# A change to a kernel

A Trainium2 kernel in raw Bass. Each change is traced through the code before it is run; then its result is given, and at the end why.

## The inputs

From the reference program:

~~~python
D_MODEL = 2048
BATCH = 1
SEQ = 256
DEPTH = 1
HEAD_DIM = 128
MIX_WIDTH = D_MODEL
A_WIDTH = MIX_WIDTH // 2
B_WIDTH = MIX_WIDTH - A_WIDTH
A_HEADS = A_WIDTH // HEAD_DIM
B_SUB_DIM = HEAD_DIM // 2
B_HEADS = B_WIDTH // (2 * B_SUB_DIM)
B_VDIM = 2 * B_SUB_DIM
IN_WIDTH = 3 * A_WIDTH + 3 * B_WIDTH
D_FF = 5632
ROPE_THETA = 500000.0
ROPE_FRACTION = 4
DILATED_PATTERNS = ((128, 1), (512, 4), (2048, 16))
Q_BLOCK = 128
EPS = 1e-6
kernel_name = "hybrid_dilated_diff_macaron_block"
_drawn_inputs = setup_inputs
def setup_inputs(seed: int = 0) -> dict:
    key = jax.random.key(seed)
    ks = jax.random.split(key, 20)
    f32 = jnp.float32
    def nrm(k, shape, scale):
        return jax.random.normal(k, shape, f32) * scale
    def gain(k, shape):
        return 1.0 + 0.02 * jax.random.normal(k, shape, f32)
    return {
        "x": jax.random.normal(ks[0], (BATCH, SEQ, D_MODEL), f32),
        "ffn1_norm": gain(ks[1], (DEPTH, D_MODEL)),
        "ffn1_w_in": nrm(ks[2], (DEPTH, D_MODEL, 2 * D_FF), D_MODEL ** -0.5),
        "ffn1_w_out": nrm(ks[3], (DEPTH, D_FF, D_MODEL), D_FF ** -0.5),
        "mix_norm": gain(ks[4], (DEPTH, D_MODEL)),
        "w_in": nrm(ks[5], (DEPTH, D_MODEL, IN_WIDTH), D_MODEL ** -0.5),
        "a_q_norm": gain(ks[6], (DEPTH, HEAD_DIM)),
        "a_k_norm": gain(ks[7], (DEPTH, HEAD_DIM)),
        "b_q_norm": gain(ks[8], (DEPTH, B_SUB_DIM)),
        "b_k_norm": gain(ks[9], (DEPTH, B_SUB_DIM)),
        "lambda_q1": nrm(ks[10], (DEPTH, B_SUB_DIM), 0.1),
        "lambda_k1": nrm(ks[11], (DEPTH, B_SUB_DIM), 0.1),
        "lambda_q2": nrm(ks[12], (DEPTH, B_SUB_DIM), 0.1),
        "lambda_k2": nrm(ks[13], (DEPTH, B_SUB_DIM), 0.1),
        "a_out_norm": gain(ks[14], (DEPTH, HEAD_DIM)),
        "b_out_norm": gain(ks[15], (DEPTH, B_VDIM)),
        "w_out": nrm(ks[16], (DEPTH, MIX_WIDTH, D_MODEL), MIX_WIDTH ** -0.5),
        "ffn2_norm": gain(ks[17], (DEPTH, D_MODEL)),
        "ffn2_w_in": nrm(ks[18], (DEPTH, D_MODEL, 2 * D_FF), D_MODEL ** -0.5),
        "ffn2_w_out": nrm(ks[19], (DEPTH, D_FF, D_MODEL), D_FF ** -0.5),
    }
def setup_inputs(seed=0):
    import zlib
    import numpy as np
    out = dict(_drawn_inputs(seed))
    spreads = {}
    factors = {'ffn1_norm': 4.724,
     'a_q_norm': 5.378,
     'a_k_norm': 5.477,
     'b_q_norm': 6.316,
     'b_k_norm': 5.483,
     'lambda_q1': 200.0,
     'a_out_norm': 99.676,
     'b_out_norm': 123.568,
     'ffn2_norm': 26.12,
     'lambda_q2': 59.568,
     'lambda_k2': 26.12}
    for name, (base, spread) in spreads.items():
        noise = np.random.default_rng([zlib.crc32(name.encode()), seed]).standard_normal(out[name].shape)
        drawn = base * np.exp(spread * noise) if base else spread * noise
        out[name] = __import__('jax').numpy.asarray(drawn.astype(out[name].dtype))
    for name, factor in factors.items():
        out[name] = (out[name] * factor).astype(out[name].dtype)
    return out
~~~

## The kernel

This version passes the check below. Parts that the changes do not touch are left out, as marked.

~~~python
from contextlib import ExitStack
import numpy as np
import concourse.bass as bass
from concourse import mybir
ALU = mybir.AluOpType
ACT = mybir.ActivationFunctionType
F32 = mybir.dt.float32
F32R = mybir.dt.float32r
I32 = mybir.dt.int32
AX_X = mybir.AxisListType.X
P = 128
SEQ = 256
# ... lines 13 to 17 left out
NC = 512
# ... lines 19 to 58 left out
Q1, Q2, X1, Q5, X2, Q3, Q6, Q7, X3, X4, X5, Q4, X6, X7, X8 = range(15)
# ... lines 60 to 116 left out
N_ROPE = 2 * TT * 16 + 2 * TT * 8
N_CONST = P + TT * SEQ + N_ROPE
def hybrid_layer_kernel(nc, x, ffn1_norm, ffn1_w_in, ffn1_w_out, mix_norm, w_in, a_q_norm, a_k_norm, b_q_norm,
                        b_k_norm, lambda_q1, lambda_k1, lambda_q2, lambda_k2, a_out_norm, b_out_norm, w_out,
                        ffn2_norm, ffn2_w_in, ffn2_w_out, consts, out):
# ... lines 122 to 125 left out
    with ExitStack() as ctx:
        def sb(name, shape, dt=F32, stack=ctx):
            return stack.enter_context(nc.sbuf_tensor(name, shape, dt))
        def sem(name):
            return ctx.enter_context(nc.semaphore(name))
        cst = sb("cst", [P, P + N_ROPE])
# ... lines 132 to 138 left out
        h_lo = sb("h_lo", [P, KD, SEQ], F32R)
        w_raw = sb("w_raw", [P, RAW, KT, NC])
        w_hi = sb("w_hi", [P, RING, UK, NC], F32R)
        w_lo = sb("w_lo", [P, RING, UK, NC], F32R)
        gains = sb("gains", [P, 4 * HD + 2 * SUB])
        dump = sb("dump", [P, NC], mybir.dt.bfloat16)
        sumsq = sb("sumsq", [P, TT, 4])
        rstd = sb("rstd", [P, TT])
        lam = sb("lam", [P, 4])
        root = sb("root", [P, 88])
        gain_col = sb("gain_col", [P, 4])
        half_rstd = sb("half_rstd", [P, TT])
        with ExitStack() as hidden:
            act_hi = sb("act_hi", [P, KF, SEQ], F32R, hidden)
            act_lo = sb("act_lo", [P, KF, SEQ], F32R, hidden)
        with ExitStack() as sums:
            b_11 = sb("b_11", [P, KS, NC], F32, sums)
            s_hi = sb("s_hi", [P, 4, KS, P], F32R, sums)
            b_21 = sb("b_21", [P, KS, NC], F32, sums)
            b_22 = sb("b_22", [P, KS, NC], F32, sums)
            b_12 = sb("b_12", [P, KS, NC], F32, sums)
            t_1 = sb("t_1", [P, KS, NC], F32, sums)
            act_raw = sb("act_raw", [P, IN_LOOPS * KT, SEQ], F32, sums)
        s_raw = t_1[:, :, :].rearrange("p k (f s) -> p f k s", s=P)
        t_raw = rows[:, 0, :, :]
        s_out_raw = rows[:, 1, :, :].rearrange("p t (f k s) -> p (t f) k s", k=UK, s=P)
        s_out_rows = rows[:, 1, :, :].rearrange("p t (f s) -> p (t f) s", s=UK * P)
        with ExitStack() as attention:
            mix_hi = sb("mix_hi", [P, KD, SEQ], F32R, attention)
            mix_lo = sb("mix_lo", [P, KD, SEQ], F32R, attention)
            qkv = sb("qkv", [P, 2, 3, TT, NC], F32, attention)
            squares = sb("squares", [P, TT, NC], F32, attention)
            rot = sb("rot", [P, 4, P], F32, attention)
            masked = sb("masked", [P, TT, SEQ], F32, attention)
            mask = sb("mask", [P, TT, SEQ], F32, attention)
            probs = sb("probs", [P, 2, TT, SEQ], F32, attention)
            weights = sb("weights", [P, TT, SEQ], F32, attention)
            qk_t = sb("qk_t", [P, 2, SEQ], F32, attention)
            w_t = sb("w_t", [P, TT, SEQ], F32, attention)
            head_sq = sb("head_sq", [P, TT, HD], F32, attention)
            head_ss = sb("head_ss", [P, TT * HEADS_C], F32, attention)
            head_rstd = sb("head_rstd", [P, TT * HEADS_C], F32, attention)
            lam_in = sb("lam_in", [P, 4, SUB], F32, attention)
            turns_a = sb("turns_a", [P, 2, 4, TT, HD // 8], F32, attention)
            turns_b = sb("turns_b", [P, 2, 4, TT, SUB // 8], F32, attention)
            lam_prod = sb("lam_prod", [P, 2, SUB], F32, attention)
            qk_ss = sb("qk_ss", [P, TT * 8], F32, attention)
            qk_rstd = sb("qk_rstd", [P, TT * 8], F32, attention)
            row_max = sb("row_max", [P, 4], F32, attention)
            neg_max = sb("neg_max", [P, 4], F32, attention)
            row_sum = sb("row_sum", [P, 4], F32, attention)
            row_inv = sb("row_inv", [P, 2, 4], F32, attention)
            neg_lam_inv = sb("neg_lam_inv", [P, 2], F32, attention)
            norm_col = sb("norm_col", [P, KD], F32, attention)
            norm_in = sb("norm_in", [KD, P], F32, attention)
        acc = [ctx.enter_context(nc.psum_tensor(f"acc{i}", [P, TT, NC], F32)) for i in range(2)]
        turn = [ctx.enter_context(nc.psum_tensor(f"turn{i}", [P, TT * NC], F32)) for i in range(2)]
        turn4 = [t[:, :].rearrange("p (k s) -> p k s", s=SEQ) for t in turn]
        qk_turn = turn[0][:, 0:NC].rearrange("p (a s) -> p a s", s=SEQ)
        head_acc = turn[0][:, 0:TT * HD].rearrange("p (t d) -> p t d", d=HD)
        w_turn = turn[0][:, NC:2 * NC].rearrange("p (a s) -> p a s", s=SEQ)
        score = turn[1][:, :].rearrange("p (c t s) -> p c t s", t=TT, s=SEQ)
        partial = [turn[1][:, i * NC:(i + 1) * NC] for i in range(2)]
        product = {1: partial[0], 5: partial[1], 6: turn[0][:, 0:NC], 7: turn[0][:, NC:2 * NC]}
        banks = acc + [turn[1][:, :].rearrange("p (t n) -> p t n", n=NC)]
        ident = cst[:, 0:P]
        at = P
        rope = []
        for half in (16, 8):
            table = cst[:, at:at + 2 * TT * half].rearrange("p (f t r) -> p f t r", f=2, t=TT)
            rope.append((table[:, 0], table[:, 1]))
            at += 2 * TT * half
        g_aq, g_ak, g_ao, g_bo = (gains[:, HD * i:HD * (i + 1)] for i in range(4))
        g_bq, g_bk = (gains[:, 4 * HD + SUB * i:4 * HD + SUB * (i + 1)] for i in range(2))
        x_landed = [sem(f"x_landed{c}") for c in range(4)]
        x_half_landed = sem("x_half_landed")
        w_half_landed = sem("w_half_landed")
        norm_landed = sem("norm_landed")
        norm_turned = sem("norm_turned")
        norm_ready = sem("norm_ready")
# ... lines 219 to 225 stand in the diff
        raw_landed = [sem(f"raw_landed{i}") for i in range(RAW)]
        hi_ready = sem("hi_ready")
        lo_ready = sem("lo_ready")
        units_used = sem("units_used")
        bank_free = [sem(f"bank_free{i}") for i in range(3)]
        rows_ready = sem("rows_ready")
        rows_turned = sem("rows_turned")
        turn_hi = sem("turn_hi")
        turn_split = sem("turn_split")
        x_squared = sem("x_squared")
        dve_chain = sem("dve_chain")
        pool_chain = sem("pool_chain")
        rstd_ready = sem("rstd_ready")
        block_landed = [sem(f"block_landed{i}") for i in range(4)]
        act_hi_ready = sem("act_hi_ready")
        act_ready = sem("act_ready")
        s_raw_ready = sem("s_raw_ready")
        s_hi_ready = sem("s_hi_ready")
        s_ready = sem("s_ready")
        sum_ready = sem("sum_ready")
        partial_copied = sem("partial_copied")
        partial_added = sem("partial_added")
        m1_copied = sem("m1_copied")
        u_added = sem("u_added")
        x_added = sem("x_added")
        up_ready = sem("up_ready")
        gated = sem("gated")
        lam_sums = sem("lam_sums")
        lam_exps = sem("lam_exps")
        qk_squared = sem("qk_squared")
        qk_summed = sem("qk_summed")
        qk_scaled = sem("qk_scaled")
        qk_normed = sem("qk_normed")
        col_ready = sem("col_ready")
        qk_turned = sem("qk_turned")
        qk_t_ready = sem("qk_t_ready")
        scored = sem("scored")
        max_ready = sem("max_ready")
        probs_ready = sem("probs_ready")
        weights_ready = sem("weights_ready")
        w_turned = sem("w_turned")
        w_t_ready = sem("w_t_ready")
        head_done = sem("head_done")
        head_moved = sem("head_moved")
        head_copied = sem("head_copied")
        stored = sem("stored")
        first_half = sem("first_half")
        last_rows = sem("last_rows")
        def place(stage, q):
            if stage == PROJ:
                return PROJ_BANK[q], PROJ_BANK[:q].count(PROJ_BANK[q])
            return q % 2, q // 2
        def wait_read(eng, stage, q):
            b, before = place(stage, q)
            eng.wait_ge(bank_free[b], READS[stage][b] + before + 1)
        def splits(n):
            loops = sum(max(0, min(n, ROWS[r] + FFN_ITERS) - ROWS[r]) for r in (R_FFN1, R_FFN2))
            return n - loops
        def in_raw(piece):
            if piece < B11:
                return w_raw[:, piece, :, :]
            return {B11: b_11, B12: b_12, B21: b_21, B22: b_22, T1: t_1}[piece][:, :, :]
        def paired(i, half):
            return lambda per, first=0: i * (2 * per) + (half * per + first)
        def turned_at(s):
            u, phase = divmod(s, 3)
            return phase == 2 and (u == HEADS or u % HEADS_C == 1 and u > 1)
        def unit_k(parts, v):
            k0, count = sum(parts[:v // 2]), parts[v // 2]
            return (k0 + UK, count - UK) if v % 2 else (k0, UK)
        def tail():
            return [(SEG * (GROUPS - 1) + i, sum(TAIL[:i]), count) for i, count in enumerate(TAIL)]
        xg_at = [1, 0, 1, 0]
        block = ctx.enter_context(nc.Block())
        @block.sync
        def _(sp):
            def load(src, col, k0, count, slot, freed=None):
                if freed is not None:
                    sp.wait_ge(lo_ready, freed)
                sp.dma_start(w_raw[:, slot % RAW, 0:count, :],
                             src[:, k0:k0 + count, bass.ds(col, NC)]).then_inc(raw_landed[slot % RAW], 16)
# ... lines 307 to 379 left out
            sp.dma_start(cst[:, P:P + N_ROPE], consts[:, P + TT * SEQ:N_CONST]).then_inc(const_landed, 16)
# ... lines 381 to 394 left out
            for g in range(GROUPS):
# ... lines 396 to 402 left out
                if g == 0:
                    sp.wait_ge(units_used, UNIT[QKV])
                    sp.dma_start(mask[:, :, :], consts[:, P:P + TT * SEQ]
# ... lines 406 to 421 left out
        def _(pe):
            def unit(u, k0, count, lhs, bank, first, last, halves=False):
                pe.wait_ge(lo_ready, u + 1)
                slot = u % RING
                for kk in range(count):
                    for t in range(TT):
# ... lines 428 to 431 left out
                        mm = nc.tensor.matmul(o, lo, w_hi[:, slot, kk, :], start=False,
                                              stop=last[t] and kk == count - 1)
                        if halves and kk == count - 1 and t == 0:
                            mm.then_inc(first_half, 1)
                mm.then_inc(units_used, 1)
            def chunk(parts, u0, vs, lhs, bank, split=None):
                for v in vs:
                    if split is not None and v % 2 == 0:
                        pe.wait_ge(turn_split, splits(split + v // 2 + 1))
                    k0, count = unit_k(parts, v)
                    unit(u0 + v, k0, count, lhs, bank, (v == 0,) * TT, (v == 2 * len(parts) - 1,) * TT)
# ... lines 443 to 445 left out
            def turn_rows(r, buf, split, pair=None, copied=None):
# ... lines 447 to 452 left out
                for k in range(4):
                    for t in range(TT):
                        mm = nc.tensor.transpose(turn4[pair][:, k, t * P:(t + 1) * P],
                                                 rows[:, buf, t, k * P:(k + 1) * P], ident)
                mm.then_inc(rows_turned, 1)
            def turn_x(c, pair, ks):
                for k in ks:
                    for t in range(TT):
                        at = c * NC + k * P
                        mm = nc.tensor.transpose(turn4[pair][:, k, t * P:(t + 1) * P], x_sb[:, t, at:at + P], ident)
# ... lines 463 to 620 left out
            def ffn(s_in, s_out, r0, n, final):
                hidden_first(s_in, r0)
                with pe.Fori(0, IN_PAIRS) as i:
                    for half in range(2):
                        hidden(s_in, i, half, r0, n)
                down(s_out, r0, n, not final)
            def turn_qk(u):
                g, n = divmod(u, HEADS_C)
                pe.wait_ge(qk_normed, 2 * g + 2)
                if u >= 2:
                    pe.wait_ge(head_copied, u - 1)
                for a in range(2):
                    for t in range(TT):
                        mm = nc.tensor.transpose(qk_turn[:, a, t * P:(t + 1) * P],
                                                 qkv[:, g % 2, a, t, n * HD:(n + 1) * HD], ident)
                mm.then_inc(qk_turned, 1)
            def scores(u):
                pe.wait_ge(qk_t_ready, u + 1)
                if u:
                    pe.wait_ge(probs_ready, u)
                subs = 2 if u < B_HEADS else 1
                width = HD // subs
                for c in range(subs):
                    part = slice(c * width, (c + 1) * width)
                    for t in range(TT):
                        mm = nc.tensor.matmul(score[:, c, t, :], qk_t[part, 0, t * P:(t + 1) * P],
                                              qk_t[part, 1, :], start=True, stop=True)
                mm.then_inc(scored, 1)
            def turn_weights(u):
                pe.wait_ge(weights_ready, u + 1)
                src = weights if u < B_HEADS else probs[:, 0]
                for kt in range(TT):
                    for t in range(TT):
                        mm = nc.tensor.transpose(w_turn[:, kt, t * P:(t + 1) * P],
                                                 src[:, t, kt * P:(kt + 1) * P], ident)
                mm.then_inc(w_turned, 1)
            def values(u):
                g, n = divmod(u, HEADS_C)
                pe.wait_ge(w_t_ready, u + 1)
                wait_read(pe, QKV, 3 * g + 2)
                if u + 1 < HEADS:
                    pe.wait_ge(qk_t_ready, u + 2)
                for t in range(TT):
                    for kt in range(TT):
                        mm = nc.tensor.matmul(head_acc[:, t, :], w_t[:, kt, t * P:(t + 1) * P],
                                              qkv[:, g % 2, 2, kt, n * HD:(n + 1) * HD],
                                              start=kt == 0, stop=kt == TT - 1)
                mm.then_inc(head_done, 1)
            def attention_step(s):
                u, phase = divmod(s, 3)
                if phase == 0:
                    if u % HEADS_C == 2 and u > 2:
                        pe.wait_ge(turn_split, splits(ROWS[R_MIX] + u // HEADS_C))
                    if 1 <= u <= HEADS:
                        turn_weights(u - 1)
                    if u < HEADS:
                        turn_qk(u)
                if phase == 1:
                    if 1 <= u <= HEADS:
                        values(u - 1)
                    if u < HEADS:
                        scores(u)
                if turned_at(s):
                    g = u // HEADS_C - 1
                    pe.wait_ge(head_copied, u)
                    pe.wait_ge(rows_ready, ROWS[R_MIX] + g + 1 - UNREADY)
                    for k in range(4):
                        for t in range(TT):
                            mm = nc.tensor.transpose(turn4[0][:, k, t * P:(t + 1) * P],
                                                     rows[:, g % 2, t, k * P:(k + 1) * P], ident)
                    mm.then_inc(rows_turned, 1)
            def project(n):
                c, j = PROJ_ORDER[n // 2]
                v = 2 * j + n % 2
                bank, before = place(PROJ, c)
                if v == 0 and bank < 2:
                    bank_wait(PROJ, bank, before)
                elif v == 0:
                    pe.wait_ge(max_ready, HEADS)
                if v % 2 == 0:
# ... lines 701 to 713 stand in the diff
                    q = 3 * g + j // 4
                    if j % 4 == 0:
                        bank_wait(QKV, q % 2, q // 2)
                    chunk(PARTS_D, UNIT[QKV] + 8 * q, range(2 * (j % 4), 2 * (j % 4) + 2), h, q % 2,
                          ROWS[R_NORMX] if q == 0 else None)
                    if g == 0 and j == 1:
                        turn_rows(ROWS[R_NORMX] + 3, xg_at[3], splits(ROWS[R_NORMX] + 2))
                    if g:
                        attention_step(SEG * (g - 1) + j)
            for s, n, count in tail():
                for m in range(count):
                    project(n + m)
                attention_step(s)
            for n in range(sum(TAIL), 2 * len(PROJ_ORDER)):
                project(n)
                if n in XG_TURN:
                    c = XG_TURN[n]
                    turn_rows(ROWS[R_NORM2] + c, xg_at[c], splits(ROWS[R_NORM2] + c), 0)
            ffn(IN2, OUT2, ROWS[R_FFN2], 1, True)
        @block.scalar
        def _(act):
            def split_hi(stage, first, last, parts):
                for v in range(first, last):
                    u = UNIT[stage] + v
                    count = unit_k(parts, v % (2 * len(parts)))[1]
                    slot = v // 2 % RAW
                    act.wait_ge(raw_landed[slot], (LANDED[stage][slot] + v // 2 // RAW + 1) * 16)
                    if u >= RING:
                        act.wait_ge(units_used, u - RING + 1)
                    k0 = v % 2 * UK
                    nc.scalar.activation(w_hi[:, u % RING, 0:count, :], w_raw[:, slot, k0:k0 + count, :],
                                         ACT.Copy).then_inc(hi_ready, 1)
            def split_in_hi(s_in, i, half, n, first, last):
                at = paired(i, half)
                for v in range(first, last):
                    later, w = divmod(v, IN_UNITS)
                    piece, k0 = IN_RAW[w]
                    if w in SUM_OF:
                        act.wait_ge(sum_ready, at(4, SUMS * n + SUM_OF[w]))
                    elif piece < B11:
                        act.wait_ge(raw_landed[piece], at(16, (LANDED[s_in][piece] + later + 3) * 16))
                    else:
                        act.wait_ge(block_landed[piece - B11], at(16, (IN_LOOPS * n + 1) * 16))
                    act.wait_ge(units_used, at(IN_UNITS, UNIT[s_in] + IN_FIRST + v - RING + 1))
                    slot = (UNIT[s_in] + IN_FIRST + half * IN_UNITS + v) % RING
                    nc.scalar.activation(w_hi[:, slot, :, :], in_raw(piece)[:, k0:k0 + UK, :],
                                         ACT.Copy).then_inc(hi_ready, 1)
            def split_out_hi(s_out, n, first, last):
                for v in range(first, last):
                    u = UNIT[s_out] + v
                    slot, k0, landed, made = out_source(v)
                    if made:
                        act.wait_ge(sum_ready, SUMS * n + 4 * IN_LOOPS + made)
                    else:
                        act.wait_ge(raw_landed[slot], (LANDED[s_out][slot] + landed) * 16)
                    act.wait_ge(units_used, u - RING + 1)
                    src = t_raw if slot == TSLOT else w_raw[:, slot, k0:k0 + UK, :]
                    nc.scalar.activation(w_hi[:, u % RING, :, :], src, ACT.Copy).then_inc(hi_ready, 1)
            def turn_split_hi(r, dst, k, pair):
                act.wait_ge(rows_turned, r + 1)
                nc.scalar.activation(dst[:, bass.ds(k, 4), :], turn4[pair], ACT.Copy).then_inc(turn_hi, 1)
            def scale_hi(c, ks, done):
                for k in ks:
                    s = nc.scalar.activation(h_hi[:, 4 * c + k, :], turn4[xg_at[c]][:, k, :], ACT.Copy,
                                             scale=norm_col[:, 4 * c + k:4 * c + k + 1])
                s.then_inc(done, 1)
            def scale_norm(c):
                act.wait_ge(rows_turned, c + 1)
                scale_hi(c, range(4), turn_hi)
            def square_x(n, c):
                for t in range(TT):
                    before = 2 * (4 * n + c) + t
                    if before:
                        act.wait_ge(x_squared, before)
                    nc.scalar.activation(dump[:, :], x_sb[:, t, c * NC:(c + 1) * NC],
                                         ACT.Square, accum_out=sumsq[:, t, c:c + 1]).then_inc(x_squared, 1)
            def copy_partial(s_in, at):
                act.wait_ge(units_used, at(IN_UNITS, UNIT[s_in] + IN_FIRST + P1 + 2))
                nc.scalar.activation(rows[:, 0, 0, :], partial[0], ACT.Copy).then_inc(partial_copied, 1)
            def copy_act(at, r0):
# ... lines 794 to 915 left out
            def copy_chunk(q):
                g, kind = divmod(q, 3)
                act.wait_ge(units_used, UNIT[QKV] + UNITS_D * (q + 1))
                if g >= 2:
                    if kind < 2:
                        act.wait_ge(qk_turned, HEADS_C * (g - 1))
                    else:
                        act.wait_ge(head_done, HEADS_C * (g - 1))
                for t in range(TT):
                    s = nc.scalar.activation(qkv[:, g % 2, kind, t, :], acc[q % 2][:, t, :], ACT.Copy,
                                             scale=rstd[:, t:t + 1])
                s.then_inc(bank_free[q % 2], 1)
                if kind < 2:
                    m = 2 * g + kind
                    if m:
                        act.wait_ge(qk_summed, m)
                    wait_read(act, QKV, q)
                    nc.scalar.activation(squares[:, :, :], qkv[:, g % 2, kind, :, :], ACT.Square).then_inc(qk_squared, 1)
            def copy_qk_t(u):
                act.wait_ge(qk_turned, u + 1)
                if u:
                    act.wait_ge(scored, u)
                if u == 0:
                    act.wait_ge(col_ready, 3)
                for a in range(2):
                    n = a + (TT if u < B_HEADS else 0)
                    s = nc.scalar.activation(qk_t[:, a, :], qk_turn[:, a, :], ACT.Copy, scale=gain_col[:, n:n + 1])
                s.then_inc(qk_t_ready, 1)
            def exps(u):
                act.wait_ge(max_ready, u + 1)
                if u:
                    act.wait_ge(w_turned, u)
                    act.wait_ge(weights_ready, u)
                subs = 2 if u < B_HEADS else 1
                for c in range(subs):
                    for t in range(TT):
                        i = TT * c + t
                        src = masked[:, t, :] if subs == 1 else score[:, c, t, :]
                        s = nc.scalar.activation(probs[:, c, t, :], src, ACT.Exp, bias=neg_max[:, i:i + 1],
                                                 scale=SCALE_A if subs == 1 else SCALE_B,
                                                 accum_out=row_sum[:, i:i + 1])
                s.then_inc(probs_ready, 1)
            def copy_w_t(u):
                act.wait_ge(w_turned, u + 1)
                if u:
                    act.wait_ge(head_done, u)
                nc.scalar.activation(w_t[:, :, :], w_turn, ACT.Copy).then_inc(w_t_ready, 1)
            def copy_head(u):
                g, n = divmod(u, HEADS_C)
                act.wait_ge(head_done, u + 1)
                if n == 0:
                    act.wait_ge(rows_turned, ROWS[R_MIX] + max(g - 1, 0))
                    act.wait_ge(rows_ready, ROWS[R_MIX] + g - UNREADY)
                if u:
                    act.wait_ge(head_copied, u)
                for t in range(TT):
                    scale = 1.0 if u < B_HEADS else row_inv[:, u % 2, t:t + 1]
                    s = nc.scalar.activation(rows[:, g % 2, t, n * HD:(n + 1) * HD], head_acc[:, t, :], ACT.Copy,
                                             scale=scale)
                s.then_inc(head_moved, 1)
                act.wait_ge(head_moved, u + 1)
                for t in range(TT):
                    i = TT * n + t
                    s = nc.scalar.activation(head_sq[:, t, :], rows[:, g % 2, t, n * HD:(n + 1) * HD], ACT.Square,
                                             accum_out=head_ss[:, i:i + 1])
                s.then_inc(head_copied, 1)
            def attention_step(s, between=None):
                u, phase = divmod(s, 3)
                if phase == 0:
                    if u < HEADS:
                        copy_qk_t(u)
                    if 1 <= u <= HEADS:
                        copy_w_t(u - 1)
                if phase == 1:
                    if 1 <= u <= HEADS:
                        copy_head(u - 1)
                    if between is not None:
                        split_hi(QKV, between, between + 1, PARTS_D)
                    if u < HEADS:
                        exps(u)
# ... lines 996 to 1002 stand in the diff
            act.wait_ge(norm_turned, 1)
            nc.scalar.activation(norm_col[:, :], turn[0][:, 0:KD], ACT.Copy).then_inc(norm_ready, 1)
            act.wait_ge(norm_ready, 1)
            act.wait_ge(half_turned, 1)
            scale_hi(0, range(2), half_hi)
            act.wait_ge(rows_turned, 1)
            scale_hi(0, range(2, 4), turn_hi)
            split_hi(IN1, 1, 4, PARTS_D)
            act.wait_ge(x_half_landed, 16)
            act.wait_ge(x_landed[0], 16)
            square_x(0, 0)
            scale_norm(1)
            scale_norm(2)
            ffn(IN1, OUT1, ROWS[R_FFN1], 0, lambda: act.wait_ge(x_landed[3], 16), False)
            for g in range(GROUPS):
                for j in range(SEG):
                    if j % 4 == 0 and 3 * g + j // 4 > 0:
                        copy_chunk(3 * g + j // 4 - 1)
                    s = SEG * (g - 1) + j - 1
                    v = 2 * (SEG * g + j) + 4
                    if s >= 0:
                        attention_step(s, v if s % 3 == 1 else None)
                    split_hi(QKV, v + (s >= 0 and s % 3 == 1), v + 2, PARTS_D)
                    if g == 0 and j == 0:
                        wait_read(act, OUT1, 3)
                        square_x(1, 3)
                    if g == 0 and j == 1:
                        turn_split_hi(ROWS[R_NORMX] + 3, h_hi, 12, xg_at[3])
                        act.wait_ge(rstd_ready, 2)
                    if g == 0 and j == 2:
                        act.wait_ge(lam_sums, 1)
                        nc.scalar.activation(lam[:, 2:4], lam[:, 0:2], ACT.Exp).then_inc(lam_exps, 1)
            copy_chunk(3 * GROUPS - 1)
            for s, n, count in tail():
                attention_step(s - 1)
                split_hi(PROJ, n + 4, n + count + 4, PARTS_D)
            attention_step(SEG * GROUPS + 2)
            for v in range(sum(TAIL) + 4, 2 * len(PROJ_ORDER) + 4):
                split_hi(PROJ, v, v + 1, PARTS_D)
                if v in XG_SQUARE:
                    wait_read(act, PROJ, XG_SQUARE[v])
                    square_x(2, XG_SQUARE[v])
                if v - 4 in XG_TURN:
                    c = XG_TURN[v - 4]
                    turn_split_hi(ROWS[R_NORM2] + c, h_hi, 4 * c, 0)
            ffn(IN2, OUT2, ROWS[R_FFN2], 1, lambda: wait_read(act, PROJ, 3), True)
        @block.vector
        def _(dve):
            chain = [0]
            def link(ins):
                chain[0] += 1
                ins.then_inc(dve_chain, 1)
                dve.wait_ge(dve_chain, chain[0])
            def split_lo(stage, first, last, parts):
                for v in range(first, last):
                    count = unit_k(parts, v % (2 * len(parts)))[1]
                    dve.wait_ge(hi_ready, UNIT[stage] + v + 1)
                    k0 = v % 2 * UK
                    slot = (UNIT[stage] + v) % RING
                    nc.vector.tensor_tensor(w_lo[:, slot, 0:count, :], w_raw[:, v // 2 % RAW, k0:k0 + count, :],
                                            w_hi[:, slot, 0:count, :].bitcast(F32),
                                            ALU.subtract).then_inc(lo_ready, 1)
            def split_in_lo(s_in, i, half, first, last):
                at = paired(i, half)
                for v in range(first, last):
                    piece, k0 = IN_RAW[v % IN_UNITS]
                    slot = (UNIT[s_in] + IN_FIRST + half * IN_UNITS + v) % RING
                    dve.wait_ge(hi_ready, at(IN_UNITS, UNIT[s_in] + IN_FIRST + v + 1))
                    nc.vector.tensor_tensor(w_lo[:, slot, :, :], in_raw(piece)[:, k0:k0 + UK, :],
                                            w_hi[:, slot, :, :].bitcast(F32), ALU.subtract).then_inc(lo_ready, 1)
            def split_out_lo(s_out, first, last):
                for v in range(first, last):
                    u = UNIT[s_out] + v
                    slot, k0, _, _ = out_source(v)
                    dve.wait_ge(hi_ready, u + 1)
                    src = t_raw if slot == TSLOT else w_raw[:, slot, k0:k0 + UK, :]
                    nc.vector.tensor_tensor(w_lo[:, u % RING, :, :], src, w_hi[:, u % RING, :, :].bitcast(F32),
                                            ALU.subtract).then_inc(lo_ready, 1)
            def weight_sum(o, a, b, op):
                nc.vector.tensor_tensor(o, a, b, op).then_inc(sum_ready, 1)
# ... lines 1083 to 1096 left out
            def inverse_root(y, src, width, done=None, count=0):
# ... lines 1098 to 1102 left out
                for step in range(3):
# ... lines 1104 to 1108 left out
                    else:
                        last.then_inc(done, 1)
                        dve.wait_ge(done, count)
# ... lines 1112 to 1441 left out
                inverse_root(head_rstd[:, TT * first:TT * last], head_ss[:, TT * first:TT * last], HD)
                for n in range(first, last):
                    for t in range(TT):
                        o = rows[:, g % 2, t, n * HD:(n + 1) * HD]
                        i = TT * n + t
                        s = nc.vector.scalar_tensor_tensor(o, o, head_rstd[:, i:i + 1], g_bo if g < B_GROUPS else g_ao,
                                                           ALU.mult, ALU.mult)
                if last == HEADS_C:
                    s.then_inc(rows_ready, 1)
            def attention_step(s):
                u, phase = divmod(s, 3)
                if phase == 1 and u < HEADS:
                    maxima(u)
            def attention_late(s):
                u, phase = divmod(s, 3)
                if phase == 1:
                    if u < HEADS:
                        finish_weights(u)
                    if u == HEADS - 1:
                        norm_heads(GROUPS - 1, 0, HEADS_C - 1)
                    if u == HEADS:
                        norm_heads(GROUPS - 1, HEADS_C - 1)
                if phase == 2 and 0 < u < HEADS and u % HEADS_C == 0:
                    norm_heads(u // HEADS_C - 1)
            def turn_mixed(s):
                g = s // 3 // HEADS_C - 1
                turn_split_lo(ROWS[R_MIX] + g, mix_hi, mix_lo, 4 * g, 0)
            split_lo(IN1, 0, 1, PARTS_D)
            dve.wait_ge(norm_ready, 1)
            dve.wait_ge(half_hi, 1)
            scale_lo(0, range(2), half_split)
            dve.wait_ge(turn_hi, 1)
            scale_lo(0, range(2, 4), turn_split)
            split_lo(IN1, 1, 4, PARTS_D)
            scale_norm(1)
            scale_norm(2)
            ffn(IN1, OUT1, ROWS[R_FFN1], 0, False)
            for g in range(GROUPS):
                for j in range(SEG):
                    s = SEG * (g - 1) + j - 1
                    if s >= 0:
                        attention_step(s)
                    if turned_at(s):
                        turn_mixed(s)
                    v = 2 * (SEG * g + j) + 4
                    split_lo(QKV, v, v + 1, PARTS_D)
                    if s >= 0:
                        attention_late(s)
                    split_lo(QKV, v + 1, v + 2, PARTS_D)
                    if g == 0 and j == 1:
                        turn_split_lo(ROWS[R_NORMX] + 3, h_hi, h_lo, 12, xg_at[3])
                        norm_factor(1)
                    if j in (6, 9):
                        scale_qk(2 * g + j // 9)
                    if g == 0 and j == 10:
                        negative_lambda()
            for s, n, count in tail():
                attention_step(s - 1)
                if turned_at(s - 1):
                    turn_mixed(s - 1)
                attention_late(s - 1)
                split_lo(PROJ, n + 4, n + count + 4, PARTS_D)
            turn_mixed(SEG * GROUPS + 2)
            for v in range(sum(TAIL) + 4, 2 * len(PROJ_ORDER) + 4):
                split_lo(PROJ, v, v + 1, PARTS_D)
                if v in XG_UPDATE:
                    c = XG_UPDATE[v]
                    update_x(PROJ, c, v - 3)
                    if c == 0:
                        dve.wait_ge(gain_landed, 32)
                    r = ROWS[R_NORM2] + c
                    gain_x(r, c, r if c == 0 else r - 1)
                if v - 4 in XG_TURN:
                    c = XG_TURN[v - 4]
                    turn_split_lo(ROWS[R_NORM2] + c, h_hi, h_lo, 4 * c, 0)
            ffn(IN2, OUT2, ROWS[R_FFN2], 1, True)
        @block.gpsimd
        def _(pool):
            chain = [0]
            def link(ins):
# ... lines 1522 to 1527 stand in the diff
                nc.gpsimd.memset(gain_col[SUB * c:SUB * c + SUB // 4, 2:4], 1.0).then_inc(col_ready, 1)
            pool.wait_ge(col_ready, 3)
            pool.wait_ge(units_used, UNIT[QKV])
            for turns, (cos, sin), norms in ((turns_a, rope[0], (g_aq, g_ak)), (turns_b, rope[1], (g_bq, g_bk))):
                half = turns.shape[4]
                for kind, gain in enumerate(norms):
                    g_1, g_2 = (gain[:, half * n:half * (n + 1)].unsqueeze(1).to_broadcast([P, TT, half]) for n in range(2))
                    for n, (f, g) in enumerate(((cos, g_1), (sin, g_2), (cos, g_2), (sin, g_1))):
                        s = nc.gpsimd.tensor_tensor(turns[:, kind, n, :, :], f, g, ALU.mult)
            link(s)
            for m in range(2 * GROUPS):
                g, kind = divmod(m, 2)
                width = SUB if g < B_GROUPS else HD
                heads, half = NC // width, width // 8
                turns = turns_b if g < B_GROUPS else turns_a
                if m:
                    pool.wait_ge(qk_normed, m)
                pool.wait_ge(qk_scaled, m + 1)
                rows4 = qkv[:, g % 2, kind, :, :].rearrange("p t (h d) -> p t h d", d=width)
                x1, x2 = rows4[:, :, :, 0:half], rows4[:, :, :, half:2 * half]
                temps = [rot[:, n, :].rearrange("p (t h r) -> p t h r", t=TT, h=heads) for n in range(4)]
                for n, v in enumerate((x1, x2, x2, x1)):
                    f = turns[:, kind, n, :, :].unsqueeze(2).to_broadcast([P, TT, heads, half])
                    s = nc.gpsimd.tensor_tensor(temps[n], v, f, ALU.mult)
                link(s)
                nc.gpsimd.tensor_tensor(x1, temps[0], temps[1], ALU.subtract)
                nc.gpsimd.tensor_tensor(x2, temps[2], temps[3], ALU.add).then_inc(qk_normed, 1)
_INS = ["x", "ffn1_norm", "ffn1_w_in", "ffn1_w_out", "mix_norm", "w_in", "a_q_norm", "a_k_norm", "b_q_norm",
        "b_k_norm", "lambda_q1", "lambda_k1", "lambda_q2", "lambda_k2", "a_out_norm", "b_out_norm", "w_out",
        "ffn2_norm", "ffn2_w_in", "ffn2_w_out"]
def kernel(**inputs):
    import concourse.bacc as bacc
    from concourse.bass_utils import run_bass_kernel_spmd
    nc = bacc.Bacc("TRN2", target_bir_lowering=False, num_devices=1, dynamic_dma_scratch_size=1024)
    arrays = {f"in_{name}": np.ascontiguousarray(inputs[name]) for name in _INS}
    arrays["in_consts"] = shape_constants()
    args = [nc.dram_tensor(n, a.shape, mybir.dt.from_np(a.dtype), kind="ExternalInput").ap()
            for n, a in arrays.items()]
    out = nc.dram_tensor("out_y", (1, SEQ, D), F32, kind="ExternalOutput").ap()
    hybrid_layer_kernel(nc, *args, out)
    r = run_bass_kernel_spmd(nc, [arrays], core_ids=[0])
    return r.results[0]["out_y"]
~~~

## The check

Each version is built for the chip and then run in the instruction-level simulator with its race detector on. The run must end, and the outputs must be finite and agree with the reference within bounds. A version can fail by a data race, a semaphore race, a deadlock, NaN or inf, wrong values, a read of memory that it has not written, or a refusal by the build. The simulator fills memory that was never written with NaN and refuses most reads of bytes that still belong to an earlier tile. The race detector takes semaphore waits and drains, with what follows from them, as order. Queue order serves between TensorE's matmuls and transposes, except in the row-tile case below; on another engine it does not order a compute instruction's write after an earlier compute instruction's read, whatever the distance. It also counts as data races, when nothing orders them, two engines on one PSUM bank and 32-partition quadrant, reads included; two matmuls from different row tiles of one tiling mode into one bank and quadrant; and two Pool instructions in which different Q7 cores both read or both write the same 16 partitions, the cores being counted from each operand's start partition. A wait on an engine's compute instruction covers its earlier compute instructions. Most reads of SBUF or PSUM bytes last written under another tensor's name are refused, padding included.

## Change 1, to the kernel above

~~~diff
--- before.py
+++ after.py
@@ -219,7 +219,8 @@
         half_turned = sem("half_turned")
         half_hi = sem("half_hi")
         half_split = sem("half_split")
-        ident_landed = sem("ident_landed")
+        ones_set = sem("ones_set")
+        ident_ready = sem("ident_ready")
         const_landed = sem("const_landed")
         mask_landed = sem("mask_landed")
         gain_landed = sem("gain_landed")
@@ -701,13 +702,18 @@
                     pe.wait_ge(turn_split, splits(ROWS[R_MIX] + j + 1))
                 k0, count = unit_k(PARTS_D, v)
                 unit(UNIT[PROJ] + n, k0, count, (mix_hi, mix_lo), bank, (v == 0,) * TT, (v == UNITS_D - 1,) * TT)
-            pe.wait_ge(ident_landed, 16)
+            def warm(count):
+                for _ in range(count):
+                    nc.tensor.transpose(turn[0][:, NC:NC + P], ident, ident)
+            pe.wait_ge(ident_ready, 1)
+            warm(12)
             pe.wait_ge(x_half_landed, 16)
             turn_x(0, xg_at[0], range(2)).then_inc(half_turned, 1)
             pe.wait_ge(norm_landed, 16)
             nc.tensor.transpose(turn[0][:, 0:KD], norm_in[:, :], ident[0:KD, 0:KD]).then_inc(norm_turned, 1)
             pe.wait_ge(x_landed[0], 16)
             turn_x(0, xg_at[0], range(2, 4)).then_inc(rows_turned, 1)
+            warm(8)
             ffn(IN1, OUT1, ROWS[R_FFN1], 0, False)
             for g in range(GROUPS):
                 for j in range(SEG):
@@ -996,7 +1002,6 @@
                 if turned_at(s):
                     g = u // HEADS_C - 1
                     turn_split_hi(ROWS[R_MIX] + g, mix_hi, 4 * g, 0)
-            act.dma_start(cst[:, 0:P], consts[:, 0:P]).then_inc(ident_landed, 16)
             act.dma_start(norm_in[:, :], ffn1_norm.rearrange("o (k p) -> (o k) p", p=P)).then_inc(norm_landed, 16)
             act.wait_ge(w_half_landed, 16)
             nc.scalar.activation(w_hi[:, 0, :, :], w_raw[:, 0, 0:UK, :], ACT.Copy).then_inc(hi_ready, 1)
@@ -1522,6 +1527,9 @@
                 chain[0] += 1
                 ins.then_inc(pool_chain, 1)
                 pool.wait_ge(pool_chain, chain[0])
+            nc.gpsimd.memset(ident, 1.0).then_inc(ones_set, 1)
+            pool.wait_ge(ones_set, 1)
+            nc.gpsimd.affine_select(ident, ident, [[-1, P]], ALU.is_equal, 0.0, 0, 1).then_inc(ident_ready, 1)
             pool.wait_ge(const_landed, 16 * 17)
             nc.gpsimd.memset(gain_col[0:HD // 4, 0:2], 1.0).then_inc(col_ready, 1)
             for c in range(2):
~~~

### Trace

1. The hunks, in order.
- Hunk 1: semaphore `ident_landed` is removed; `ones_set` and `ident_ready` are added.
- Hunk 2, PE: the wait on `ident_landed` becomes `pe.wait_ge(ident_ready, 1)`. `warm(12)` follows it and `warm(8)` follows the second `turn_x`. Each is a transpose of `ident` into `turn[0][:, NC:NC + P]`, with no increment.
- Hunk 3, ACT: the DMA into `cst[:, 0:P]` is removed, with its increment.
- Hunk 4, Pool: `memset(ident, 1.0)` incrementing `ones_set`, a wait on it, then an in-place `affine_select` incrementing `ident_ready`.

2. Semaphores. One more net, against 256 per core. `ones_set` goes 0 to 1 and is awaited at 1 by Pool; `ident_ready` goes 0 to 1 and is awaited at 1 by PE. Each has a single increment, so no wait can be met two ways. The Pool lines stand before `pool.wait_ge(const_landed, 16 * 17)` and depend on nothing else, so no cycle forms. The diff replaces the one printed wait on `ident_landed`.

3. Who writes `ident` before its first read? `ident = cst[:, 0:P]`. The memset writes all 128 partitions, columns 0 to 127, under the name `cst`. `pool.wait_ge(ones_set, 1)` orders `affine_select` after it, which also meets the cross-core rule for two Pool instructions. Both operands start at partition 0. The SP DMA writes `cst[:, P:P + N_ROPE]`, columns from 128 up, disjoint bytes. Every other printed reader of `ident` is on PE, behind `ident_ready`. Operands are fp32 in SBUF, legal for GpSimd.

4. Value of `ident`. The arguments are pattern `[[-1, P]]`, `is_equal`, `0.0, 0, 1`. Read as fill 0.0, base 0, partition multiplier 1, the index is p − j; where it is 0 the 1.0 stays, elsewhere 0.0, which is the identity. The Trainium skill does not say how the arguments are ordered, so this stays a reading.

5. The removed ACT DMA carried no wait of its own. `norm_in` is still loaded and still increments `norm_landed`.

6. PSUM banks. `turn[i]` is `[P, TT * NC]` fp32. `score` splits it as c, t, s with s = 256 and two values of c, and `SEQ` 256 over 128 rows gives TT = 2, so 1024 columns, 4 KiB, two banks. Columns 0 to 511 of `turn[0]` are its first bank, 512 to 1023 its second. The warm output is columns 512 to 639, the second bank, all 128 partitions, so all four quadrants. In `turn4[0]`, slice k covers columns 256k to 256k+255: k = 0, 1 in the first bank, k = 2, 3 in the second. The warm output is therefore `turn4[0][:, 2, 0:128]`.

7. `warm(12)`. It runs before any other PSUM access on PE. Chunk 0 uses `xg_at[0] = 1`, so both `turn_x` calls write `turn[1]`. The norm transpose writes `turn[0][:, 0:KD]`, first bank. ACT reads that after `norm_turned`, an increment on a later PE instruction, which covers the twelve. All are full-array TensorE writes in queue order. `norm_turned` closes this one.

8. `warm(8)` against the opening ACT and DVE reads. It is issued after the transpose that raises `rows_turned` to 1, and carries no increment, so `norm_turned`, `half_turned` and `rows_turned` ≥ 1 do not cover it. What may run beside it?
- ACT `activation(norm_col, turn[0][:, 0:KD])`: first bank of `turn[0]`; the warm writes go to the second bank. No shared bank.
- ACT `scale_hi(0, range(2), half_hi)` and `scale_hi(0, range(2, 4), turn_hi)`: `turn4[xg_at[0]]`, that is `turn[1]`, two other banks.
- DVE `scale_lo(0, ...)`: its body is left out. It is called with c = 0 after the matching ACT increments, for a chunk that PE turned into `turn[1]`.
- ACT `square_x(0, 0)` and `split_hi`, DVE `split_lo`: SBUF only.
None of the printed accesses touches the second bank of `turn[0]`.

9. First readers of that bank. `xg_at[1] = 0`, so ACT `scale_norm(1)` reads `turn4[0][:, k, :]` for k = 0 to 3, including columns 512 to 639. It first does `act.wait_ge(rows_turned, c + 1)`, here 2. Before `warm(8)` PE has raised `rows_turned` once. The second increment must come from inside `ffn(IN1, ...)`, which stands after `warm(8)` on the PE queue. The Trainium skill, PSUM page, states that matmuls start and complete in program order, and the check lets a wait on an engine's compute instruction cover its earlier compute instructions. So `rows_turned` ≥ 2 orders all eight writes before the ACT read. DVE `scale_norm(1)` is left out; it needs chunk 1 turned, which happens after the warm writes as well.

10. Is data overwritten? Chunk 1 is turned into `turn[0]` inside `hidden_first`, which is left out but called from `ffn` after `warm(8)`. `turn_x` writes every k and t of the pair, so columns 512 to 639 (k = 2, t = 0) get the real data after the identity. Chunk 3, `xg_at[3] = 0`, comes later still. At the time of either warm call the bank holds nothing live. `w_turn` and `product[7]` use the same columns far later, behind waits on later PE instructions.

11. Written-bits. The warm transposes are fp32; the same page notes that an fp32 transpose sets the bits of its outputs and that a group's first matmul clears only its own bank. They land between no open accumulation: the first `unit` group starts inside `ffn`, after them, in `acc` banks. The next writers of these columns are transposes of the same kind, already repeated over this bank by `turn_rows`, each opening its own write. The start flag of the `product[7]` group is left out; by then chunk 1 and chunk 3 have set the same bits without the change, so the state it meets is unaltered.

12. Neighbours on PE and legality. `ident` as both operands is two SBUF reads of `[128, 128]` fp32, output `[128, 128]` fp32 inside one bank, 512 bytes per partition. The neighbours are `turn_x` transposes at tile row 0 into `turn[1]` and the norm transpose at start partition 0 into another bank, so no two row tiles meet in one bank. The `.then_inc` calls stay on the instructions returned by `turn_x`, so no count moves. No space is added.

13. Weighing. No fault follows from the printed lines. The riskiest new access is `warm(8)` writing `turn[0][:, NC:NC + P]` without an increment; `xg_at = [1, 0, 1, 0]` keeps the concurrent reads in `turn[1]` and the first bank of `turn[0]`, and `act.wait_ge(rows_turned, c + 1)` at value 2 orders the first read of that bank. The remaining doubt is the argument order of `affine_select`, which would show as a refusal or wrong values. The version is expected to pass.

Verdict before the run: it passes the check (chance of passing: 85 in 100).

### Result

The version failed with a data race.

~~~text
RaceCondition: Serialization hazard (Pool instruction with Q7 core 4 writing SBUF partitions 64-79 then Pool instruction with Q7 core 0 writing SBUF partitions 64-79): the earlier instruction is Pool instruction #7 and engine Pool is only synchronized with Pool instructions through #5 when the current instruction issues; two Q7 cores both reading, or both writing, the same 16 SBUF partitions at the same time can corrupt data and hang the Pool engine (seen on trn2 hardware). Make the Pool engine wait for the earlier instruction's completion before it issues the current one.
Earlier instruction:
I-12067 :  PL TensorScalarAffineSelect wait:S[ones_set]>=1 out=[dt.float32@cst_set:[[224, 128], [1, 128]]] in=[R[Pool_zero], dt.float32@cst_set:[[224, 128], [1, 128]]] base=0 pattern=[[-1, 128]] channel_multiplier=1 compare_op=AluOpType.is_equal fill_value=nan  update:S[ident_ready]++1
Current instruction:
I-12071 :  PL Memset out=[dt.float32@gain_col_set+258:[[4, 16], [1, 2]]] mode=Const constant=1065353216  update:S[col_ready]++1
~~~

## Trying a fix

The message pairs two Pool writes. The earlier, #7, is the `affine_select` on `ident`: it starts at partition 0, so core 4 writes partitions 64-79. The current one is the `c = 1` memset: offset 258 in rows of 4 elements is partition 64, column 2, with 16 partitions. Cores are counted from that start, so core 0 writes partitions 64-79, although the bytes differ. Pool is synchronized only through #5, likely the memset that `ones_set` covers. `const_landed` counts DMAs and orders nothing here. The added `affine_select` line raises `ident_ready`, which only PE awaits. Pool needs its own wait on that count before the memset. The end of the new prologue also covers every later Pool instruction. The other printed Pool operands appear to start at partition 0, and the wait on `col_ready` follows the memsets.

~~~diff
--- before.py
+++ after.py
@@ -1531,4 +1531,5 @@
             pool.wait_ge(ones_set, 1)
             nc.gpsimd.affine_select(ident, ident, [[-1, P]], ALU.is_equal, 0.0, 0, 1).then_inc(ident_ready, 1)
+            pool.wait_ge(ident_ready, 1)
             pool.wait_ge(const_landed, 16 * 17)
             nc.gpsimd.memset(gain_col[0:HD // 4, 0:2], 1.0).then_inc(col_ready, 1)
~~~

Pool now waits until `affine_select` completes before any `gain_col` memset issues, so cores 4 and 0 cannot both write partitions 64-79. `ident_ready` still rises once to 1; PE and Pool only read it, and `affine_select` needs nothing after it, so no cycle forms. No space or count changes. The remaining risk is a fault hidden behind this one: the message prints `fill_value=nan` beside `R[Pool_zero]`, likely a placeholder because the fill comes from the register. Chance of passing: 92 in 100.

The patched version passed the check.

The run confirms that one wait on `ident_ready` ends the race, and its agreeing outputs bear out the reading of `fill_value=nan` as harmless; the patched version was not run on a chip. The patch cures the fault and keeps the whole change. It gives up only the overlap of the select with the memsets that start at partition 0. By the printed lines a place directly before the `c = 1` memset should also serve; that place was not run.

## Why change 1 failed

The rule comes from the check: two Pool instructions in which different Q7 cores both read or both write the same 16 partitions need a completion wait or an explicit drain between them, even where the bytes differ, and cores are counted from each operand's start partition.

Before the change the printed lines had no full-width Pool write ahead of these memsets. The other two memsets start at partition 0, and `pool.wait_ge(col_ready, 3)` orders what follows. The message says that the overlap can corrupt data and hang the Pool engine on trn2.

The trace in hindsight. Step 3 checked only the pair up to the select: "`pool.wait_ge(ones_set, 1)` orders `affine_select` after it, which also meets the cross-core rule for two Pool instructions." No step went on to the Pool instructions after the select, and step 12 covered "Neighbours on PE" only. The increment of `ident_ready` was weighed for PE alone, so the printed `gain_col` memsets went unvisited. Step 13's "No fault follows from the printed lines" is therefore false, and so is its claim that the argument order of `affine_select` was the remaining doubt.

Step 7's "All are full-array TensorE writes" is also wrong, since the norm transpose uses `ident[0:KD, 0:KD]`. This had no effect on the result.

The trace named no second fault. The `affine_select` arguments it doubted, and both `warm` calls, stand unchanged in the patched version, which passed.

To carry over. When a Pool instruction is added, list the Pool instructions before it that no wait yet covers, and those after it up to the next Pool wait that covers its completion. Map partitions to Q7 cores from each operand's start partition, for reads as for writes. Under this check, a full-width Pool write followed by a Pool write that starts at partition 64 needs a completion wait or an explicit drain, even in another tensor.
